# A change to a kernel

A Trainium2 kernel in raw Bass. Each change is traced through the code before it is run; then its result is given, and at the end why.

## The inputs

From the reference program:

~~~python
D_MODEL = 1024
BATCH = 1
SEQ = 256
DEPTH = 1
MEM_LEN = 256
W_A = D_MODEL
A_CONV = 3
W_B = D_MODEL
B_CONV = 31
X_HEADS = 4
X_HEAD_DIM = D_MODEL // X_HEADS
W_X = X_HEADS * X_HEAD_DIM
N_BRANCH = 3
N_IN = 3 * W_A + 2 * W_B + W_X + N_BRANCH * D_MODEL
SPLITS = [W_A, 2 * W_A, 3 * W_A, 3 * W_A + 2 * W_B, 3 * W_A + 2 * W_B + W_X]
N_GROUPS = 4
EXPERTS_PER_GROUP = 8
N_EXPERTS = N_GROUPS * EXPERTS_PER_GROUP
TOP_K_IN_GROUP = 2
D_FF_EXPERT = D_MODEL // 2
EPS = 1e-6
kernel_name = "hybrid_gated_conv_xattn_hmoe"
_drawn_inputs = setup_inputs
def setup_inputs(seed: int = 0) -> dict:
    key = jax.random.key(seed)
    ks = jax.random.split(key, 26)
    f32 = jnp.float32
    nrm = lambda k, shape, scale: jax.random.normal(k, shape, f32) * scale
    L, D = DEPTH, D_MODEL
    return {
        "x": nrm(ks[0], (BATCH, SEQ, D), 1.0),
        "mem": nrm(ks[1], (BATCH, MEM_LEN, D), 1.0),
        "mix_norm_g": 1.0 + nrm(ks[2], (L, D), 0.02),
        "mem_norm_g": 1.0 + nrm(ks[3], (L, D), 0.02),
        "w_in": nrm(ks[4], (L, D, N_IN), D ** -0.5),
        "b_gate": nrm(ks[5], (L, N_BRANCH * D), 0.02),
        "conv_a_w": nrm(ks[6], (L, A_CONV, W_A), A_CONV ** -0.5),
        "w_out_a": nrm(ks[7], (L, W_A, D), W_A ** -0.5),
        "b_glu": nrm(ks[8], (L, 2 * W_B), 0.02),
        "conv_b_w": nrm(ks[9], (L, B_CONV, W_B), B_CONV ** -0.5),
        "conv_b_b": nrm(ks[10], (L, W_B), 0.02),
        "ln_b_g": 1.0 + nrm(ks[11], (L, W_B), 0.02),
        "ln_b_b": nrm(ks[12], (L, W_B), 0.02),
        "w_out_b": nrm(ks[13], (L, W_B, D), W_B ** -0.5),
        "b_out_b": nrm(ks[14], (L, D), 0.02),
        "w_kv": nrm(ks[15], (L, D, 2 * W_X), D ** -0.5),
        "w_out_x": nrm(ks[16], (L, W_X, D), W_X ** -0.5),
        "w_o": nrm(ks[17], (L, D, D), D ** -0.5),
        "ffn_norm_g": 1.0 + nrm(ks[18], (L, D), 0.02),
        "w_group": nrm(ks[19], (L, D, N_GROUPS), D ** -0.5),
        "b_group": nrm(ks[20], (L, N_GROUPS), 0.01),
        "w_router": nrm(ks[21], (L, D, N_EXPERTS), D ** -0.5),
        "b_router": nrm(ks[22], (L, N_EXPERTS), 0.01),
        "w_gate_up": nrm(ks[23], (L, N_EXPERTS, D, 2 * D_FF_EXPERT), D ** -0.5),
        "w_down": nrm(ks[24], (L, N_EXPERTS, D_FF_EXPERT, D), D_FF_EXPERT ** -0.5),
        "final_norm_g": 1.0 + nrm(ks[25], (D,), 0.02),
    }
def setup_inputs(seed=0):
    import zlib
    import numpy as np
    out = dict(_drawn_inputs(seed))
    spreads = {}
    factors = {'mem_norm_g': 8.0,
     'b_gate': 5.542,
     'b_glu': 2.888,
     'conv_b_b': 2.955,
     'ln_b_g': 28.153,
     'ln_b_b': 24.594,
     'b_out_b': 19.254,
     'b_group': 50.04,
     'b_router': 36.1,
     'final_norm_g': 7.851,
     'ffn_norm_g': 6.869}
    for name, (base, spread) in spreads.items():
        noise = np.random.default_rng([zlib.crc32(name.encode()), seed]).standard_normal(out[name].shape)
        drawn = base * np.exp(spread * noise) if base else spread * noise
        out[name] = jnp.asarray(drawn.astype(out[name].dtype))
    for name, factor in factors.items():
        out[name] = (out[name] * factor).astype(out[name].dtype)
    return out
~~~

## The kernel

This version passes the check below. Parts that the changes do not touch are left out, as marked.

~~~python
import concourse.bass as bass
from concourse import mybir
from contextlib import ExitStack
D = 1024
T = 256
P = 128
KT = D // P
TT = T // P
HEADS = 4
HEAD_DIM = D // HEADS
TAPS_A = 3
TAPS_B = 31
GROUPS = 4
EPG = 8
E = GROUPS * EPG
FF = 512
EPS = 1e-6
SLOTS = 64
MAX_ROUNDS = T // SLOTS
PAIRS = E // 2
TURNS = PAIRS // 2
# ... lines 22 to 39 left out
for _name, _n in (("ident", P), ("ones", P), ("before", P), ("fold", SLOTS), ("slot_row", P), ("desc_g", GROUPS), ("desc_e", E)):
# ... lines 41 to 67 left out
AX = mybir.AxisListType
def hybrid_moe_kernel(nc, x, mem, w_dense, w_experts, w_route, cols, rows, consts, out):
    ctx = ExitStack()
    with ctx:
# ... lines 72 to 89 left out
        xeT = at("xeT", A0, [2, KT, 2, 2 * SLOTS], r32)
# ... lines 91 to 103 left out
        hT = at("hT", B0, [4, 2, 2 * SLOTS], r32)
        y_hi = at("y_hi", B0 + 4 * KB, [D], r32)
        y_lo = [at("y_lo0", A0 + 28 * KB, [FF], r32), at("y_lo1", B0 + 30 * KB, [FF], r32)]
        last_hT = at("last_hT", A0, [4, 2, 2 * SLOTS], r32)
        last_y = at("last_y", A0 + 8 * KB, [2, D], r32)
        gu_sb = at("gu_sb", B0 + 24 * KB, [2 * FF])
        silu_sb = at("silu_sb", B0 + 28 * KB, [4, 2, SLOTS])
# ... lines 111 to 113 left out
        pick2 = at("pick2", S0, [2, TT, 3 * SLOTS], bf16)
        ident_bf = at("ident_bf", S0 + 2 * KB, [P], bf16)
        fold2 = at("fold2", S0 + 2 * KB + 256, [2, SLOTS])
# ... lines 117 to 134 left out
        rank_tab = at("rank_tab", S4, [TT, (MAX_ROUNDS + 1) * PAIRS, 2])
        S5 = S4 + 4 * TT * (MAX_ROUNDS + 1) * PAIRS * 2
        comb = at("comb", S5, [TT, PAIRS, WEIGHT_COLS], bf16)
        S6 = S5 + (2 * TT * PAIRS * WEIGHT_COLS + 63) // 64 * 64
        stat = at("stat", S6, [24])
        slot_sums = at("slot_sums", S6 + 96, [2, 3])
        loops = at("loops", S6 + 128, [2], i32)
        either_bf = at("either_bf", S6 + 192, [TT, PAIRS], bf16)
        before_bf = at("before_bf", S6 + 256, [P], bf16)
        ones_bf = at("ones_bf", S6 + 512, [P], bf16)
        ps = ctx.enter_context(nc.psum_tensor("ps", [P, 8, 512], f32))
        def c_(name):
            return cst[:, CST[name][0]:CST[name][1]]
        ident, ones, before, fold = c_("ident"), c_("ones"), c_("before"), c_("fold")
        def vec(name, c, k=0):
            a = COL[name] + k * KT + c
            return col[:, a:a + 1]
        def sem(name):
            return ctx.enter_context(nc.semaphore(name))
        first_quarter_loaded, second_quarter_loaded, third_half_loaded = map(
            sem, ("first_quarter_loaded", "second_quarter_loaded", "third_half_loaded"))
        first_quarter_lo = sem("first_quarter_lo")
        raw_loaded = [sem(f"raw_loaded{s}") for s in range(RAW)]
        hi_made, lo_made, half_used = sem("hi_made"), sem("lo_made"), sem("half_used")
        bank_free = [sem(f"bank_free{b}") for b in range(RING)]
        mem_loaded, cst_loaded, col_loaded = map(sem, ("mem_loaded", "cst_loaded", "col_loaded"))
        wr_loaded, ffn_loaded, final_loaded, xagain_loaded = map(sem, ("wr_loaded", "ffn_loaded", "final_loaded", "xagain_loaded"))
        fill_ready = sem("fill_ready")
        x_tile_loaded = [sem("x_tile0_loaded"), sem("x_tile1_loaded")]
        sumsq, meansq, root, scaled, xT_turned, x_hi, x_lo = map(sem, ("sumsq", "meansq", "root", "scaled", "xT_turned", "x_hi", "x_lo"))
        memT_turned, mem_hi, mem_lo = map(sem, ("memT_turned", "mem_hi", "mem_lo"))
        glu_value, glu_gate, u_ready = map(sem, ("glu_value", "glu_gate", "u_ready"))
        a_value, a_cv, a_prod, a_hi, a_lo = map(sem, ("a_value", "a_cv", "a_prod", "a_hi", "a_lo"))
        gate_made, merged_a, merged_x, merged_all, merged_hi, merged_lo = map(
            sem, ("gate_made", "merged_a", "merged_x", "merged_all", "merged_hi", "merged_lo"))
        q_made, k_made, v_made = map(sem, ("q_made", "k_made", "v_made"))
        scored, score_max, exps, prob_made, probs_turned, probsT_made, attended, att_hi, att_lo = map(
            sem, ("scored", "score_max", "exps", "prob_made", "probs_turned", "probsT_made", "attended", "att_hi", "att_lo"))
        conv_step, ln_sum, ln_centred, ln_square, ln_sumsq, ln_var, ln_root, ln_scaled, b_silu, b_hi, b_lo = map(
            sem, ("conv_step", "ln_sum", "ln_centred", "ln_square", "ln_sumsq", "ln_var", "ln_root", "ln_scaled", "b_silu", "b_hi", "b_lo"))
        x2_made, z_made, z_part0, z_rest, z_part1, z_part2, zT_turned, zT_made, logits_done = map(
            sem, ("x2_made", "z_made", "z_part0", "z_rest", "z_part1", "z_part2", "zT_turned", "zT_made", "logits_done"))
# ... lines 177 to 182 stand in the diff
        fold2_made, gate_folded, up_folded = map(sem, ("fold2_made", "gate_folded", "up_folded"))
        silu_made, h_made, h_hi, h_lo = map(sem, ("silu_made", "h_made", "h_hi", "h_lo"))
        y_rest = sem("y_rest")
        rank_consts, rounds_made, first_gathered, first_xeT_hi, first_xeT_made = map(
            sem, ("rank_consts", "rounds_made", "first_gathered", "first_xeT_hi", "first_xeT_made"))
        y_hi_made, y_lo_made, combined = map(sem, ("y_hi_made", "y_lo_made", "combined"))
        sumsq3, out_made, stored = map(sem, ("sumsq3", "out_made", "stored"))
        last_hi, last_lo, last_down, weighed, last_rstd, out1_made = map(
            sem, ("last_hi", "last_lo", "last_down", "weighed", "last_rstd", "out1_made"))
        ident_made, w_o_done, inverses, pool_chain = map(sem, ("ident_made", "w_o_done", "inverses", "pool_chain"))
        dve_chain, warm_ready, warm_used = map(sem, ("dve_chain", "warm_ready", "warm_used"))
        ln_mean_made, ln_rstd_made, conv_summed, squares_summed = map(
            sem, ("ln_mean_made", "ln_rstd_made", "conv_summed", "squares_summed"))
        X2_BANK = (6, 0, 1, 0)
        LOGIT_BANK = (7, 6)
        Y = [ps[:, b, :] for b in range(4)]
        G0, G1 = ps[:, 4, :], ps[:, 5, :]
        DN = [ps[:, 6, :], ps[:, 7, :]]
        def sums(t):
            return ps[:, 2 * t:2 * t + 2, :].rearrange("p a b -> p (a b)")
        def raw_slot(u):
            return (u + 2) % RAW_DENSE, u // RAW_DENSE
        RAW_BASE = [0] * RAW
        for u in range(N_UNITS):
            RAW_BASE[raw_slot(u)[0]] += 1
        def expert_slot(m):
            return (m + 4) % RAW
        def raw_flat(slot, h):
            return raw[:, slot, h * HALF:(h + 1) * HALF]
        def raw_half(slot, h):
            return raw_flat(slot, h).rearrange("p (a b) -> p a b", b=T)
        def conv_half(buf, N):
            return buf[:, N % CONV, :].rearrange("p (a b) -> p a b", b=T)
        def expert_half(buf, N):
            fourth = hi_last if buf is hi else lo_last
            return fourth[:, :] if N % (CONV + 1) == CONV else buf[:, N % (CONV + 1), :]
        NL = GROUPS + E
        R, route_at = {}, 0
        for name, n in (("logit", NL), ("g_max", 0), ("m1", 0), ("m2", 0), ("low", 0), ("diff", 0), ("p_g", 0),
                        ("w1", 0), ("w2", 0), ("g_exp", GROUPS), ("g_hot", GROUPS), ("e_masked", E), ("e1", E),
                        ("e2", E), ("tmp", E), ("member", E), ("weight", E), ("scale", E), ("total", PAIRS)):
# ... lines 224 to 230 left out
        def gathered_view():
            return ps[:, 6:8, :].rearrange("p a (c x s) -> p (a c) x s", x=2, s=SLOTS)
        FIRST_GATHER = ((0, 2, 4), (2, 4, 6), (4, 8, 7))
        def first_gathered_view(piece):
            c0, c1, bank = FIRST_GATHER[piece]
            return ps[:, bank, 0:(c1 - c0) * 2 * SLOTS].rearrange("p (c x s) -> p c x s", x=2, s=SLOTS)
        block = ctx.enter_context(nc.Block())
        @block.sync
        def _(sp):
# ... lines 240 to 281 left out
            with sp.Fori(1, TURNS) as j:
                turn_loads(j, j, j - 1)
            sp.wait_ge(loops_made, 1)
            last_turn = nc.sync.value_load(loops[0:1, 0:1], min_val=TURNS - 1, max_val=MAX_ROUNDS * TURNS - 1)
            with sp.If(last_turn > TURNS - 1):
                with sp.Fori(TURNS, last_turn + 1) as j:
                    turn_loads(j, j % TURNS, (j + (TURNS - 1)) % TURNS)
            for q in (4, 5):
                sp.wait_ge(lo_made, 2 * STEP * last_turn + lo_of(q + 6))
                load(expert_slot(q + 6), 1, TURNS - 1, q)
            sp.wait_ge(lo_made, 2 * STEP * last_turn + (DENSE + 18))
            sp.dma_start(raw[:, 0, 0:D], rows[1:2, :].to_broadcast([P, D])).then_inc(final_loaded, 16)
            for t, g, made, count in ((0, 0, out1_made, 1), (0, 1, out_made, 1), (1, 1, out_made, 2)):
                sp.wait_ge(made, count)
                sp.dma_start(out[t * P:(t + 1) * P, g * 512:(g + 1) * 512],
                             x3[:, t, g * 512:(g + 1) * 512]).then_inc(stored, 16)
            sp.wait_ge(stored, 16 * 2 * TT)
        @block.gpsimd
        def _(pool):
            for i in range(4):
                pool.wait_ge(glu_value, i + 1)
                pool.wait_ge(glu_gate, i + 1)
                nc.gpsimd.tensor_tensor(u_sb[:, 2 * i:2 * i + 2, :], u_sb[:, 2 * i:2 * i + 2, :],
                                        gate[:, 2 * i:2 * i + 2, :], ALU.mult).then_inc(u_ready, 1)
            pool_steps = [0]
            def pool_link(ins):
                pool_steps[0] += 1
                ins.then_inc(pool_chain, 1)
                pool.wait_ge(pool_chain, pool_steps[0])
            w1, w2, diff, p_g = R["w1"], R["w2"], R["diff"], R["p_g"]
            def three_parts(values, columns, done):
                for k in range(2):
                    pool_link(nc.gpsimd.tensor_copy(columns(k), values))
                    pool_link(nc.gpsimd.tensor_tensor(values, values, columns(k), ALU.subtract))
                nc.gpsimd.tensor_copy(columns(2), values).then_inc(done, 1)
            rstd_t = stat[:, 20:22]
            scale, total, weight = R["scale"], R["total"], R["weight"]
            pool.wait_ge(member_made, 1)
            pool_link(nc.gpsimd.tensor_tensor(scale, R["member"], wide(rstd_t, E), ALU.mult))
            scale_columns = comb[:, :, :, 3:9].rearrange("p t q (x k) -> p t x q k", x=2)
            three_parts(scale.rearrange("p t (x q) -> p t x q", x=2), lambda k: scale_columns[:, :, :, :, k], comb_made)
            pool.wait_ge(inverses, 2)
            pool_link(nc.gpsimd.tensor_tensor(w1, w1, p_g, ALU.mult))
            pool_link(nc.gpsimd.tensor_tensor(w1, w1, rstd_t, ALU.mult))
            pool_link(nc.gpsimd.tensor_tensor(w2, diff, w1, ALU.mult))
            pool_link(nc.gpsimd.tensor_tensor(weight, R["e1"], wide(w1, E), ALU.mult))
            pool_link(nc.gpsimd.tensor_tensor(R["tmp"], R["e2"], wide(w2, E), ALU.mult))
# ... lines 329 to 334 stand in the diff
            ins.then_inc(rounds_made, 1)
        def stage_of(n):
            name = UNITS[n // 2][0]
            g = UNITS[n // 2][2] % D // 512
            return name, 2 * g + n % 2
        @block.scalar
        def _(act):
            def make_hi(N, slot, loaded, h):
                if N == 2:
                    act.wait_ge(third_half_loaded, 16)
                else:
                    act.wait_ge(raw_loaded[slot], loaded)
                if N >= CONV:
                    act.wait_ge(half_used, N - (CONV - 1))
                return nc.scalar.activation(conv_half(hi, N), raw_half(slot, h), ACT.Copy)
            def dense_hi(N):
                if N < DENSE:
                    slot, before_ = raw_slot(N // 2)
                    make_hi(N, slot, 16 * (before_ + 1), N % 2).then_inc(hi_made, 1)
                else:
                    m = (N - DENSE) // 2
                    slot = expert_slot(m)
                    make_hi(N, slot, 16 * (RAW_BASE[slot] + 1 + m // RAW), N % 2).then_inc(hi_made, 1)
            act.wait_ge(warm_ready, 1)
            nc.scalar.activation(stat[:, 23:24], stat[:, 23:24], ACT.Sqrt).then_inc(warm_used, 1)
            for t in range(TT):
                act.wait_ge(x_tile_loaded[t], 16)
                nc.scalar.activation(conv[:, 4 * t:4 * t + 4, :].rearrange("p a b -> p (a b)"), x_sb[:, t, :],
                                     ACT.Square, accum_out=stat[:, t:t + 1]).then_inc(sumsq, 1)
                act.wait_ge(meansq, t + 1)
                nc.scalar.activation(stat[:, 6 + t:7 + t], stat[:, 4 + t:5 + t], ACT.Sqrt).then_inc(root, 1)
            act.wait_ge(col_loaded, 16)
            for c in range(KT):
                act.wait_ge(xT_turned, c // 2 + 1)
                nc.scalar.activation(inA[:, 0, c, :], ps[:, 4 + c // 2, (c % 2) * T:(c % 2 + 1) * T], ACT.Copy,
# ... lines 370 to 420 left out
            def expert_xeT(i, par):
                act.wait_ge(gathered, i)
                nc.scalar.activation(xeT[:, par, :, :, 0:SLOTS], gathered_view(), ACT.Copy).then_inc(xeT_hi, 1)
# ... lines 424 to 464 left out
            for n in range(DENSE):
                name, q4 = stage_of(n)
                bank, b = ps[:, n % RING, :], n % RING
                two = slice(2 * q4, 2 * q4 + 2)
# ... lines 469 to 545 left out
            for piece, (c0, c1, _) in enumerate(FIRST_GATHER):
                act.wait_ge(first_gathered, piece + 1)
                nc.scalar.activation(xeT[:, 0, c0:c1, :, 0:SLOTS], first_gathered_view(piece), ACT.Copy).then_inc(first_xeT_hi, 1)
            act.wait_ge(x2_made, 4)
            expert_hi(0, 0, 3)
            def first_slots_again(i, par):
                act.wait_ge(pick_made, i + 1)
                nc.scalar.activation(pick2[:, par, :, 2 * SLOTS:3 * SLOTS], pick2[:, par, :, 0:SLOTS],
# ... lines 554 to 561 left out
            def hT_hi(count, hT=hT):
                act.wait_ge(h_made, count)
                nc.scalar.activation(hT[:, :, :, 0:SLOTS], h_sb[:, :, :, :], ACT.Copy).then_inc(h_hi, 1)
            def slot_folds(i, par):
                act.wait_ge(slot_sums_made, i + 1)
                for x in range(2):
                    last = nc.scalar.activation(fold2[:, x, :], fold, ACT.Copy, scale=slot_sums[:, par, 1 + x:2 + x])
                last.then_inc(fold2_made, 1)
            def step(j, r, turn_before=None):
                last_pair = turn_before is not None and r == 1
                start = isinstance(j, int) and j == 0 and r == 0
                i = 2 * j + r
                at_half = 0 if start else STEP * r - 4
                used = 2 * STEP * j + (DENSE + at_half)
                def more(*halves):
                    for k in halves:
                        expert_hi(j, at_half, k)
                if start:
                    first_slots_again(0, 0)
                    more(4, 5, 6)
                else:
                    more(2)
                    if not isinstance(j, int):
                        y_out(used)
                    more(3)
                    if not isinstance(j, int):
                        y_out_lo(i - 1 if turn_before is None else 2 * turn_before + (r + 1))
                    more(4, 5)
                    act.wait_ge(half_used, used)
                    hT_hi(i)
                    more(6)
                more(7)
                act.wait_ge(half_used, used + 4)
                if not start:
                    act.wait_ge(gate_folded, i)
# ... lines 597 to 603 stand in the diff
                    expert_xeT(i + 1, (r + 1) % 2)
                    first_slots_again(i + 1, (r + 1) % 2)
                act.wait_ge(slotted, i + 1)
                nc.scalar.activation(put_parts[:, r, :], G0[:, 0:PUT_AT + T], ACT.Copy).then_inc(put_made, 1)
                if start:
                    more(8)
                    slot_folds(i, r)
                    more(9)
                else:
                    more(9)
                    slot_folds(i, r)
                    more(10)
                act.wait_ge(half_used, used + 8)
                act.wait_ge(slot_sums_made, i + 1)
                if not start:
                    act.wait_ge(up_folded, i)
                nc.scalar.activation(gu_sb[:, FF:2 * FF], G1, ACT.Copy, scale=slot_sums[:, r, 0:1]).then_inc(up_out, 1)
                if not start and not last_pair:
                    more(11)
                act.wait_ge(gate_folded, i + 1)
                if not start:
                    act.wait_ge(h_lo, i)
                nc.scalar.activation(silu_sb[:, :, :, :].rearrange("p f x s -> p (f x s)"), G0, ACT.Silu).then_inc(silu_made, 1)
                if last_pair:
                    more(11)
                    hT_hi(i + 1, last_hT)
                if not start:
                    more(12, 13)
            step(0, 0)
            step(0, 1)
            act.wait_ge(loops_made, 1)
            last_turn = nc.scalar.value_load(loops[0:1, 0:1], min_val=TURNS - 1, max_val=MAX_ROUNDS * TURNS - 1)
            turn_before = nc.scalar.value_load(loops[0:1, 1:2], min_val=TURNS - 2, max_val=MAX_ROUNDS * TURNS - 2)
            with act.Fori(1, last_turn) as j:
# ... lines 638 to 675 left out
        def _(dve):
            chain = [0]
            def link(ins):
                chain[0] += 1
                ins.then_inc(dve_chain, 1)
                dve.wait_ge(dve_chain, chain[0])
# ... lines 682 to 691 left out
            def rstd(sums, mean, rooted, r):
                roots[0] += 1
                nc.vector.tensor_scalar(stat[:, mean:mean + 2], stat[:, sums:sums + 2], 1.0 / D, EPS,
                                        ALU.mult, ALU.add).then_inc(meansq, 1)
                dve.wait_ge(root, roots[0])
                link(nc.vector.reciprocal(stat[:, r:r + 2], stat[:, rooted:rooted + 2]))
            nc.vector.memset(stat[:, 23:24], 1.0).then_inc(warm_ready, 1)
            nc.vector.memset(fill_bf[:, :], 0.0).then_inc(fill_ready, 1)
            for t in range(TT):
                dve.wait_ge(sumsq, t + 1)
                roots[0] += 1
                nc.vector.tensor_scalar(stat[:, 4 + t:5 + t], stat[:, t:t + 1], 1.0 / D, EPS,
                                        ALU.mult, ALU.add).then_inc(meansq, 1)
                dve.wait_ge(root, roots[0])
                link(nc.vector.reciprocal(stat[:, 20 + t:21 + t], stat[:, 6 + t:7 + t]))
# ... lines 707 to 709 left out
            for quarter, ks in enumerate((slice(0, KT // 2), slice(KT // 2, KT))):
# ... lines 711 to 736 left out
            def softmax_max(h):
# ... lines 738 to 741 left out
                link(nc.vector.tensor_reduce(m, ps[:, 6 + h % 2, :].rearrange("p (t m) -> p t m", t=TT), AX.X,
                                             ALU.max, negate=True))
                nc.vector.tensor_scalar(m, m, HEAD_DIM ** -0.5, None, ALU.mult).then_inc(score_max, 1)
            def softmax_norm(h):
                dve.wait_ge(exps, 2 * h + 2)
                s = 16 + 2 * (h % 2)
                link(nc.vector.reciprocal(stat[:, s:s + 2], stat[:, s:s + 2]))
# ... lines 749 to 758 left out
            def conv_taps(count):
                for s in range(conv_done[0], min(conv_done[0] + count, TAPS_B * KT)):
                    shift, c = s // KT, s % KT
                    w = vec("conv_b", c, TAPS_B - 1 - shift)
                    if shift == 0:
                        dve.wait_ge(u_ready, c // 2 + 1)
                        nc.vector.tensor_scalar(conv[:, c, :], u_sb[:, c, :], w, vec("conv_b_b", c), ALU.mult,
                                                ALU.add).then_inc(conv_step, 1)
                    else:
                        dve.wait_ge(conv_step, s - KT + 1)
                        nc.vector.scalar_tensor_tensor(conv[:, c, shift:T], u_sb[:, c, 0:T - shift], w,
                                                       conv[:, c, shift:T], ALU.mult, ALU.add).then_inc(conv_step, 1)
# ... lines 771 to 775 left out
            def conv_sum():
                dve.wait_ge(conv_step, TAPS_B * KT)
                nc.vector.tensor_reduce(ln_rstd[:, :], over_tiles(conv[:, :, :]), AX.X, ALU.add).then_inc(conv_summed, 1)
            def square_sum():
                dve.wait_ge(ln_square, 2)
                dve.wait_ge(ln_centred, 2)
                nc.vector.tensor_reduce(ln_mean[:, :], over_tiles(u_sb[:, :, :]), AX.X, ALU.add).then_inc(squares_summed, 1)
# ... lines 783 to 789 left out
            def ln_variance():
                dve.wait_ge(ln_sumsq, 1)
                nc.vector.tensor_scalar(ln_rstd[:, :], ps[:, 7, 0:T], 1.0 / D, EPS, ALU.mult, ALU.add).then_inc(ln_var, 1)
# ... lines 793 to 804 left out
            def z_scaled(g, t):
                dve.wait_ge(ffn_loaded, 16)
                dve.wait_ge(x2_made, 2 * g + t + 1)
                half_row = slice(g * 512, (g + 1) * 512)
                nc.vector.tensor_tensor(z_sb[:, t, half_row], x2[:, t, half_row], ffn_row[:, half_row], ALU.mult).then_inc(z_made, 1)
            def z_remainder(g, t):
                dve.wait_ge(z_made, 2 * g + t + 1)
                dve.wait_ge(z_part0, 2 * g + t + 1)
                half_row = slice(g * 512, (g + 1) * 512)
                nc.vector.tensor_tensor(z_sb[:, t, half_row], z_sb[:, t, half_row], z_parts[:, 0, t, half_row],
                                        ALU.subtract).then_inc(z_rest, 1)
            def z_third(g, t):
                dve.wait_ge(z_rest, 2 * g + t + 1)
                dve.wait_ge(z_part1, 2 * g + t + 1)
                half_row = slice(g * 512, (g + 1) * 512)
# ... lines 820 to 836 left out
            for n in range(DENSE):
# ... lines 838 to 841 left out
                two = slice(2 * q4, 2 * q4 + 2)
                if name in ("a_c", "a_b", "out_a", "out_x", "out_b"):
                    dve.wait_ge(half_used, n + 1)
                if name == "a_c":
# ... lines 846 to 852 left out
                    for shift in range(1, TAPS_A):
                        for c in (2 * q4, 2 * q4 + 1):
                            dve.wait_ge(a_cv, 2 * TAPS_A * q4 + 2 * (shift - 1) + c % 2 + 1)
                            nc.vector.scalar_tensor_tensor(gate[:, c, shift:T], a_mid[:, c, 0:T - shift],
                                                           vec("conv_a", c, TAPS_A - 1 - shift),
                                                           gate[:, c, shift:T], ALU.mult, ALU.add).then_inc(a_cv, 1)
# ... lines 859 to 868 left out
                elif name == "out_x":
                    dve.wait_ge(gate_made, 4 + q4 + 1)
                    link(nc.vector.tensor_tensor(part[:, :, :], bank2, gate[:, two, :], ALU.mult))
                    dve.sem_inc(bank_free[b], 1)
                    nc.vector.tensor_tensor(merged[:, two, :], merged[:, two, :], part[:, :, :], ALU.add).then_inc(merged_x, 1)
                    dve.wait_ge(merged_x, q4 + 1)
                elif name == "out_b":
                    dve.wait_ge(gate_made, 8 + q4 + 1)
                    for k in range(2):
                        c = 2 * q4 + k
                        link(nc.vector.scalar_tensor_tensor(part[:, k, :], bank2[:, k, :], vec("b_out", c),
                                                            gate[:, c, :], ALU.add, ALU.mult))
                    dve.sem_inc(bank_free[b], 1)
                    nc.vector.tensor_tensor(merged[:, two, :], merged[:, two, :], part[:, :, :], ALU.add).then_inc(merged_all, 1)
                elif name == "w_o" and n % 2 == 1:
# ... lines 884 to 886 left out
                    for t in range(TT):
# ... lines 888 to 898 left out
                        nc.vector.tensor_tensor(x2[:, t, 512 * g:512 * g + 512], ps[:, (n - 1 + t) % RING, :],
                                                x_again[:, t, 512 * g:512 * g + 512], ALU.add).then_inc(x2_made, 1)
# ... lines 901 to 930 left out
            link(nc.vector.tensor_reduce(stat[:, 8:10], stat[:, 0:4].rearrange("p (t g) -> p t g", g=2), AX.X, ALU.add))
            roots[0] += 1
            nc.vector.tensor_scalar(stat[:, 4:6], stat[:, 8:10], 1.0 / D, EPS, ALU.mult, ALU.add).then_inc(meansq, 1)
            z_third(0, 1)
            dve.wait_ge(root, roots[0])
            link(nc.vector.reciprocal(stat[:, 20:22], stat[:, 6:8]))
# ... lines 937 to 940 left out
            def first_hot(hot, values, top, desc):
                link(nc.vector.tensor_reduce(top, values, AX.X, ALU.max))
                nc.vector.scalar_tensor_tensor(hot[:, 0, :], values[:, 0, :], top[:, 0:1], desc, ALU.is_equal, ALU.mult)
                link(nc.vector.scalar_tensor_tensor(hot[:, 1, :], values[:, 1, :], top[:, 1:2], desc, ALU.is_equal,
                                                    ALU.mult))
                link(nc.vector.tensor_reduce(low, hot, AX.X, ALU.max))
# ... lines 947 to 949 left out
            nc.vector.scalar_tensor_tensor(logit[:, 0, :], ps[:, LOGIT_BANK[0], 0:NL], stat[:, 20:21], br, ALU.mult, ALU.add)
            link(nc.vector.scalar_tensor_tensor(logit[:, 1, :], ps[:, LOGIT_BANK[1], 0:NL], stat[:, 21:22], br, ALU.mult, ALU.add))
# ... lines 952 to 954 left out
            link(is_low(g_hot, 1, GROUPS))
            link(nc.vector.tensor_scalar(g_hot, g_hot, -1.0, BIG, ALU.add, ALU.mult))
            for t in range(TT):
                ins = nc.vector.tensor_tensor(e_masked[:, t, :].rearrange("p (g e) -> p g e", e=EPG),
                                              logit[:, t, GROUPS:NL].rearrange("p (g e) -> p g e", e=EPG),
                                              g_hot[:, t, :].rearrange("p (g o) -> p g o", o=1).to_broadcast([P, GROUPS, EPG]),
                                              ALU.add)
            link(ins)
            first_hot(e1, e_masked, m1, c_("desc_e"))
            is_low(e1, 0, E)
            link(is_low(e1, 1, E))
            link(nc.vector.scalar_tensor_tensor(e_masked, e1, -4.0 * BIG, e_masked, ALU.mult, ALU.add))
            first_hot(e2, e_masked, m2, c_("desc_e"))
            nc.vector.tensor_tensor(diff, m2, m1, ALU.subtract).then_inc(route_for_exp, 1)
            is_low(e2, 0, E)
            link(is_low(e2, 1, E))
            link(nc.vector.tensor_tensor(member, e1, e2, ALU.add))
            nc.vector.tensor_tensor(either_bf[:, :, :], member[:, :, 0:PAIRS], member[:, :, PAIRS:E], ALU.add).then_inc(member_made, 1)
            def xeT_lo(i, par):
                dve.wait_ge(xeT_hi, i)
                nc.vector.tensor_tensor(xeT[:, par, :, :, SLOTS:2 * SLOTS], gathered_view(),
                                        xeT[:, par, :, :, 0:SLOTS].bitcast(f32), ALU.subtract).then_inc(xeT_made, 1)
            def make_pick(par, q):
                slots = c_("slot_row")[:, 0:SLOTS].rearrange("p (t x s) -> p t x s", t=1, x=1).to_broadcast([P, TT, 2, SLOTS])
                of_slot = rank_tab[:, :, q, :].rearrange("p t o (x c) -> p t (o x) c", c=1).to_broadcast([P, TT, 2, SLOTS])
                both = pick2[:, par, :, 0:2 * SLOTS].rearrange("p t (x s) -> p t x s", s=SLOTS)
                nc.vector.tensor_tensor(both, slots, of_slot, ALU.is_equal).then_inc(pick_made, 1)
            dve.wait_ge(route_exp, 1)
            link(nc.vector.tensor_reduce(p_g, g_exp, AX.X, ALU.add))
            nc.vector.reciprocal(p_g, p_g).then_inc(inverses, 1)
            dve.wait_ge(ranked, 1)
            rk = ps[:, 5, 0:2 * PAIRS].rearrange("p (t e) -> p t e", e=PAIRS)
            for x, of in enumerate((member[:, :, 0:PAIRS], member[:, :, PAIRS:E])):
                ins = nc.vector.scalar_tensor_tensor(rank_tab[:, :, 0:PAIRS, x], rk, 1.0, of, ALU.add, ALU.mult)
            ins.then_inc(rank_made, 1)
            dve.wait_ge(rank_made, 1)
            make_pick(0, slice(0, 1))
            dve.wait_ge(route_exp, 2)
            link(nc.vector.tensor_scalar(w1, diff, 1.0, None, ALU.add))
# ... lines 994 to 1016 stand in the diff
                                        put_parts[:, par, 0:WEIGHT_COLS].bitcast(f32).rearrange("p (v k) -> p v k", k=3),
                                        AX.X, ALU.add).then_inc(slot_sums_made, 1)
            def hT_lo(count, hT=hT):
                dve.wait_ge(h_made, count)
                dve.wait_ge(h_hi, count)
                nc.vector.tensor_tensor(hT[:, :, :, SLOTS:2 * SLOTS], h_sb[:, :, :, :], hT[:, :, :, 0:SLOTS].bitcast(f32),
                                        ALU.subtract).then_inc(h_lo, 1)
            def y_out_lo(g, bank, done):
                nc.vector.tensor_tensor(y_lo[g][:, :], bank, y_hi[:, g * 512:(g + 1) * 512].bitcast(f32),
                                        ALU.subtract).then_inc(done, 1)
            def step(j, r, last_turn_=False):
                first = isinstance(j, int)
                last_pair = last_turn_ and r == 1
                i = 2 * j + r
                start = first and i == 0
                at_half = 0 if start else STEP * r - 4
                def more(*halves):
                    for k in halves:
                        expert_lo(j, at_half, k)
                if start:
                    more(4, 5, 6, 7)
                else:
                    more(2, 3)
                    more(4, 5, 6, 7, 8)
                if not last_pair:
                    xeT_lo(i + 1, (r + 1) % 2)
                slot_weights(i, r)
                if start:
                    more(8)
                else:
                    hT_lo(i)
                more(9)
                if last_pair:
                    more(10)
                elif not start:
                    more(10, 11)
                if not last_turn_:
                    dve.wait_ge(slotted, i + 1)
                    make_pick(r, slice(r + 2, r + 3) if first else bass.ds(2 * j + (r + 2), 1))
# ... lines 1056 to 1061 left out
                up = G1[:, 0:4 * SLOTS].rearrange("p (f o s) -> p f o s", o=1, s=SLOTS).to_broadcast([P, 4, 2, SLOTS])
# ... lines 1063 to 1070 left out
            dve.wait_ge(loops_made, 1)
            last_turn = nc.vector.value_load(loops[0:1, 0:1], min_val=TURNS - 1, max_val=MAX_ROUNDS * TURNS - 1)
# ... lines 1073 to 1079 left out
            for g in range(2):
                dve.wait_ge(last_hi, g + 1)
                half_row = slice(g * 512, (g + 1) * 512)
# ... lines 1083 to 1085 left out
            def weigh(t, g):
                half_row = slice(g * 512, (g + 1) * 512)
                dve.wait_ge(sumsq3, 2 * t + g + 1)
                nc.vector.tensor_tensor(x3[:, t, half_row], Y[2 * t + g], raw[:, 0, half_row], ALU.mult).then_inc(weighed, 1)
            def mean_square(t):
                dve.wait_ge(sumsq3, 2 * t + 2)
                link(nc.vector.tensor_reduce(stat[:, 8 + t:9 + t], stat[:, 2 * t:2 * t + 2], AX.X, ALU.add))
                nc.vector.tensor_scalar(stat[:, 4 + t:5 + t], stat[:, 8 + t:9 + t], 1.0 / D, EPS, ALU.mult, ALU.add).then_inc(meansq, 1)
# ... lines 1094 to 1109 left out
        def _(pe):
# ... lines 1111 to 1173 left out
            def contraction(N, acts, tile_done=None):
# ... lines 1175 to 1177 left out
                for t in range(TT):
                    dst = ps[:, (N - h + t) % RING, :]
                    for k in range(4):
                        tok = slice(t * P, (t + 1) * P)
# ... lines 1182 to 1296 left out
            mm(ps[:, 5, 0:PAIRS], before_bf[:, :], either_bf[:, 0, :], start=True, stop=True)
            mm(ps[:, 5, PAIRS:2 * PAIRS], ones_bf[:, :], either_bf[:, 0, :], start=True, stop=False)
            mm(ps[:, 5, PAIRS:2 * PAIRS], before_bf[:, :], either_bf[:, 1, :], start=False, stop=True)
            mm(ps[:, 5, 2 * PAIRS:3 * PAIRS], ones_bf[:, :], either_bf[:, 0, :], start=True, stop=False)
            mm(ps[:, 5, 2 * PAIRS:3 * PAIRS], ones_bf[:, :], either_bf[:, 1, :], start=False, stop=True).then_inc(ranked, 1)
            def first_gather(piece):
                c0, c1, bank = FIRST_GATHER[piece]
                for part_ in range(3):
                    pe.wait_ge((z_part0, z_part1, z_part2)[part_], TT if c1 <= 4 else 2 * TT)
                    for t in range(TT):
                        for c in range(c0, c1):
                            last = mm(ps[:, bank, (c - c0) * 2 * SLOTS:(c - c0 + 1) * 2 * SLOTS],
                                      z_parts[:, part_, t, c * P:(c + 1) * P], pick2[:, 0, t, 0:2 * SLOTS],
# ... lines 1310 to 1312 left out
            def gather(i, par, tiles=range(KT)):
                pe.wait_ge(pick_made, i + 1)
                for c in tiles:
                    dst = ps[:, 6 + c // 4, c % 4 * 2 * SLOTS:(c % 4 + 1) * 2 * SLOTS]
                    for k in range(3 * TT):
                        part_, t = k // TT, k % TT
                        last = mm(dst, z_parts[:, part_, t, c * P:(c + 1) * P],
                                  pick2[:, par, t, 0:2 * SLOTS],
# ... lines 1321 to 1355 left out
                pe.wait_ge(y_hi_made, count)
                for g in range(2):
                    last = mm(DN[g], minus_ident[:, :], y_hi[:, g * 512:(g + 1) * 512], start=False, stop=True,
                              skip_group_check=True)
                last.then_inc(y_rest, 1)
            pe.wait_ge(pick_made, 1)
            for piece in range(3):
                first_gather(piece)
            def step(j, r, q, turn_before=None):
                first = isinstance(j, int)
                last_pair = turn_before is not None and r == 1
                i = 2 * j + r
                pair_before = i - 1 if turn_before is None else 2 * turn_before + (r + 1)
                start = first and i == 0
                at_half = 0 if start else STEP * r - 4
                if not start:
                    pe.wait_ge(xeT_made, i)
                    pe.wait_ge(silu_made, i)
                gate_or_up(j, at_half, 0, r, (1, 1, 2, 2) if start else ())
                if start:
                    pe.wait_ge(first_xeT_made, 3)
                if not first:
                    y_remainder(pair_before)
                gate_or_up(j, at_half, 1, r)
                if not first:
                    pe.wait_ge(put_made, pair_before)
                    pe.wait_ge(y_lo_made, 2 * pair_before)
                    combine(r, (0,))
                gate_or_up(j, at_half, 2, r)
                if not first:
                    combine(r, (1,))
                gate_or_up(j, at_half, 3, r)
                if not last_pair:
                    gather(i + 1, (r + 1) % 2, (0, 1, 2, 3))
# ... lines 1390 to 1396 stand in the diff
                pe.wait_ge(gate_out, i + 1)
                pe.wait_ge(first_again, i + 1)
                def picked(t, x):
                    return pick2[:, r, t, x * SLOTS:(x + 2) * SLOTS]
                for t in range(TT):
                    if start and t == 0:
                        pe.wait_ge(comb_made, 2)
                        pe.wait_ge(ident_made, 1)
                    for x in range(2):
                        mm(G0[:, 0:WEIGHT_COLS], picked(t, x), comb[:, t, q, :].rearrange("p o k -> p (o k)"),
                           start=(t == 0 and x == 0), stop=(t == TT - 1 and x == 1), skip_group_check=True)
                for t in range(TT):
                    for x in range(2):
                        last = mm(G0[:, PUT_AT + t * P:PUT_AT + (t + 1) * P], picked(t, x), ident_bf[:, :],
                                  start=(x == 0), stop=(x == 1), skip_group_check=True)
                last.then_inc(slotted, 1)
                gate_or_up(j, at_half, 5, r)
                gate_or_up(j, at_half, 6, r)
                gate_or_up(j, at_half, 7, r)
                pe.wait_ge(fold2_made, i + 1)
                pe.wait_ge(put_made, i + 1)
                for f in range(FF // P):
                    last = mm(G0[:, f * 2 * SLOTS:(f + 1) * 2 * SLOTS], gu_sb[:, f * P:(f + 1) * P],
                              fold2[:, :, :].rearrange("p x s -> p (x s)"), start=True, stop=True, skip_group_check=True)
                last.then_inc(gate_folded, 1)
                def fold_up():
                    pe.wait_ge(up_out, i + 1)
                    for f in range(FF // P):
                        last = mm(G1[:, f * SLOTS:(f + 1) * SLOTS], gu_sb[:, FF + f * P:FF + (f + 1) * P], fold,
                                  start=True, stop=True, skip_group_check=True)
                    last.then_inc(up_folded, 1)
                if not start:
                    if not last_pair:
                        pe.wait_ge(xeT_made, i + 1)
                    pe.wait_ge(h_lo, i)
                    down(j, at_half, 8, 0)
                    if last_pair:
                        fold_up()
                    down(j, at_half, 9, 0)
                    down(j, at_half, 10, 1)
                    down(j, at_half, 11, 1)
                if not last_pair:
                    fold_up()
            step(0, 0, slice(0, 1))
            step(0, 1, slice(1, 2))
            last_turn = nc.tensor.value_load(loops[0:1, 0:1], min_val=TURNS - 1, max_val=MAX_ROUNDS * TURNS - 1)
            turn_before = nc.tensor.value_load(loops[0:1, 1:2], min_val=TURNS - 2, max_val=MAX_ROUNDS * TURNS - 2)
            with pe.Fori(1, last_turn) as j:
                step(j, 0, bass.ds(j % TURNS * 2, 1))
                step(j, 1, bass.ds(j % TURNS * 2 + 1, 1))
            step(last_turn, 0, slice(PAIRS - 2, PAIRS - 1), turn_before)
            step(last_turn, 1, slice(PAIRS - 1, PAIRS), turn_before)
            def last_down_half(k, x):
                N = DENSE + 2 * STEP - 4 + k
                h = k % 2
                pe.wait_ge(lo_made, 2 * STEP * last_turn + (N + 1))
                for g in range(2):
                    for kt in range(2):
                        for w in (hi, lo):
                            a = kt * D + g * 512
                            last = mm((G0, G1)[g], last_hT[:, 2 * h + kt, x, :], expert_half(w, N)[:, a:a + 512],
                                      start=(k == 0 and kt == 0 and w is hi),
                                      stop=(k == 3 and kt == 1 and w is lo), skip_group_check=True)
                    if k == 3:
                        last.then_inc(last_down, 1)
                if k < 3:
                    last.then_inc(half_used, 1)
            pe.wait_ge(silu_made, 2 * last_turn + 2)
            pe.wait_ge(h_made, 2 * last_turn + 2)
            pe.wait_ge(h_lo, 2 * last_turn + 2)
            last_down_half(0, 0)
            last_down_half(1, 0)
            last_down_half(2, 1)
            y_remainder(2 * last_turn + 1)
            last_down_half(3, 1)
            pe.wait_ge(put_made, 2 * last_turn + 1)
            pe.wait_ge(y_lo_made, 4 * last_turn + 2)
            combine(0)
            pe.wait_ge(put_made, 2 * last_turn + 2)
            for t in range(TT):
                for g in range(2):
                    pe.wait_ge(last_lo, g + 1)
                    for part_ in range(2):
# ... lines 1480 to 1482 left out
def kernel(x, mem, mix_norm_g, mem_norm_g, w_in, b_gate, conv_a_w, w_out_a, b_glu,
# ... lines 1484 to 1496 left out
    put_const("fold", np.concatenate([np.eye(SLOTS), np.eye(SLOTS)]))
    put_const("slot_row", np.arange(P) % SLOTS + 1)
# ... lines 1499 to 1507 left out
    gate_up = np.asarray(w_gate_up[0]).reshape(2, PAIRS, KT, P, 2, FF).transpose(1, 4, 0, 3, 2, 5).reshape(PAIRS, 4, P, UNIT)
    down = np.asarray(w_down[0]).reshape(2, PAIRS, FF // P, P, D).transpose(1, 0, 3, 2, 4).reshape(PAIRS, 2, P, UNIT)
# ... lines 1510 to 1528 left out
~~~

## The check

Each version is built for the chip and then run in the instruction-level simulator with its race detector on. The run must end, and the outputs must be finite and agree with the reference within bounds. A version can fail by a data race, a semaphore race, a deadlock, NaN or inf, wrong values, a read of memory that it has not written, or a refusal by the build. The simulator fills memory that was never written with NaN and refuses most reads of bytes that still belong to an earlier tile.

## Change 1, to the kernel above

~~~diff
--- before.py
+++ after.py
@@ -177,6 +177,7 @@
         route_for_exp, route_exp, member_made, ranked, rank_made = map(
             sem, ("route_for_exp", "route_exp", "member_made", "ranked", "rank_made"))
         loops_made, comb_made = sem("loops_made"), sem("comb_made")
+        most_counted = sem("most_counted")
         first_again = sem("first_again")
         pick_made, put_made, gathered, xeT_hi, xeT_made = map(sem, ("pick_made", "put_made", "gathered", "xeT_hi", "xeT_made"))
         gate_out, up_out, slotted, slot_sums_made = map(sem, ("gate_out", "up_out", "slotted", "slot_sums_made"))
@@ -329,6 +330,14 @@
             pool_link(nc.gpsimd.tensor_tensor(weight, weight, R["tmp"], ALU.add))
             pool_link(nc.gpsimd.tensor_tensor(total, weight[:, :, 0:PAIRS], weight[:, :, PAIRS:E], ALU.add))
             three_parts(total, lambda k: comb[:, :, :, k], comb_made)
+            most, more_turns, further = stat[:, 12:13], stat[:, 13:14], stat[:, 14:15]
+            pool.wait_ge(most_counted, 1)
+            pool_link(nc.gpsimd.tensor_scalar(more_turns, most, float(SLOTS), float(TURNS), ALU.is_gt, ALU.mult))
+            for r in range(2, MAX_ROUNDS):
+                pool_link(nc.gpsimd.tensor_scalar(further, most, float(SLOTS * r), float(TURNS), ALU.is_gt, ALU.mult))
+                pool_link(nc.gpsimd.tensor_tensor(more_turns, more_turns, further, ALU.add))
+            nc.gpsimd.tensor_scalar(loops[:, 1:2], more_turns, float(TURNS - 2), None, ALU.add)
+            nc.gpsimd.tensor_scalar(loops[:, 0:1], more_turns, float(TURNS - 1), None, ALU.add).then_inc(loops_made, 1)
             for r in range(1, MAX_ROUNDS + 1):
                 ins = nc.gpsimd.tensor_scalar(rank_tab[:, :, r * PAIRS:(r + 1) * PAIRS, :], rank_tab[:, :, 0:PAIRS, :],
                                               -float(SLOTS * r), None, ALU.add)
@@ -597,7 +606,7 @@
                 nc.scalar.activation(gu_sb[:, 0:FF], G0, ACT.Copy).then_inc(gate_out, 1)
                 if start:
                     act.wait_ge(comb_made, 2)
-                    act.wait_ge(loops_made, 1)
+                    act.wait_ge(most_counted, 1)
                 else:
                     more(8)
                 if not last_pair:
@@ -994,23 +1003,18 @@
             nc.vector.reciprocal(w1, w1).then_inc(inverses, 1)
             z_third(1, 0)
             z_third(1, 1)
-            make_pick(1, slice(1, 2))
             def first_xeT_lo(piece):
                 c0, c1, _ = FIRST_GATHER[piece]
                 dve.wait_ge(first_xeT_hi, piece + 1)
                 nc.vector.tensor_tensor(xeT[:, 0, c0:c1, :, SLOTS:2 * SLOTS], first_gathered_view(piece),
                                         xeT[:, 0, c0:c1, :, 0:SLOTS].bitcast(f32), ALU.subtract).then_inc(first_xeT_made, 1)
-            for piece in range(3):
-                first_xeT_lo(piece)
+            first_xeT_lo(0)
+            first_xeT_lo(1)
             expert_lo(0, 0, 2)
+            first_xeT_lo(2)
+            make_pick(1, slice(1, 2))
+            nc.vector.tensor_reduce(stat[:, 12:13], ps[:, 5, 2 * PAIRS:3 * PAIRS], AX.X, ALU.max).then_inc(most_counted, 1)
             expert_lo(0, 0, 3)
-            link(nc.vector.tensor_reduce(stat[:, 12:13], ps[:, 5, 2 * PAIRS:3 * PAIRS], AX.X, ALU.max))
-            link(nc.vector.tensor_scalar(stat[:, 13:14], stat[:, 12:13], float(SLOTS), float(TURNS), ALU.is_gt, ALU.mult))
-            for r in range(2, MAX_ROUNDS):
-                link(nc.vector.tensor_scalar(stat[:, 14:15], stat[:, 12:13], float(SLOTS * r), float(TURNS), ALU.is_gt, ALU.mult))
-                link(nc.vector.tensor_tensor(stat[:, 13:14], stat[:, 13:14], stat[:, 14:15], ALU.add))
-            nc.vector.tensor_scalar(loops[:, 1:2], stat[:, 13:14], float(TURNS - 2), None, ALU.add)
-            nc.vector.tensor_scalar(loops[:, 0:1], stat[:, 13:14], float(TURNS - 1), None, ALU.add).then_inc(loops_made, 1)
             def slot_weights(i, par):
                 dve.wait_ge(put_made, i + 1)
                 nc.vector.tensor_reduce(slot_sums[:, par, :],
@@ -1390,7 +1394,7 @@
                 if not start:
                     pe.wait_ge(h_made, i)
                 else:
-                    pe.wait_ge(loops_made, 1)
+                    pe.wait_ge(most_counted, 1)
                 gate_or_up(j, at_half, 4, r)
                 if not last_pair:
                     gather(i + 1, (r + 1) % 2, (4, 5, 6, 7))
~~~

### Trace

1. The hunks in order.
- Hunk 1: a new semaphore `most_counted`.
- Hunk 2 (GpSimd): the loop-count arithmetic arrives here; it reads `stat[:, 12:13]`, writes `stat[:, 13:15]` and `loops[:, 0:2]`, waits on `most_counted`, increments `pool_chain` and `loops_made`.
- Hunk 3 (ScalarE, `start` step): the wait on `loops_made` becomes a wait on `most_counted`.
- Hunk 4 (VectorE): `make_pick(1, ...)` moves behind `first_xeT_lo(2)`; `expert_lo(0, 0, 2)` moves before `first_xeT_lo(2)`; the max over `ps[:, 5, 32:48]` moves before `expert_lo(0, 0, 3)`, loses its `link` and increments `most_counted`; the arithmetic leaves.
- Hunk 5 (TensorE, `start` step): the wait on `loops_made` becomes a wait on `most_counted`.

2. Hunk 2, legality and values. All operands are SBUF (`stat`, `loops`), so the ban on GpSimd touching PSUM is kept; the PSUM read stays on VectorE. `MAX_ROUNDS` = 256/64 = 4, `TURNS` = 8. The loop runs r = 2, 3 with thresholds 128 and 192; the first instruction uses 64. For `most` = 70: `more_turns` = 8, `loops` = (15, 14). For `most` = 256: 24, giving 31 and 30, equal to `max_val` = 4·8−1 and 4·8−2. The arithmetic is carried over unchanged. Whether GpSimd accepts `is_gt` with `mult`, or an fp32 input with an int32 output in `tensor_scalar`, the Trainium skill does not say; the GpSimd code already printed casts only fp32 to bf16 in `tensor_copy`. This stays a small open risk of refusal.

3. Hunk 2, ordering of `stat`. `most` is written by the VectorE reduce carrying `.then_inc(most_counted, 1)` and read after `pool.wait_ge(most_counted, 1)`. Each of the five steps on `more_turns` and `further` goes through `pool_link`, so read-after-write and the rewrite of `further` at r = 3 are behind `pool_chain` waits. Could VectorE later overwrite columns 12 to 14 while GpSimd works? The printed later uses of `stat` are columns 0 to 9 in `mean_square`; `slot_sums` is a separate tensor at `S6 + 96`. The softmax's use of its own `stat` columns lies far earlier in the VectorE stream. No printed line collides there.

4. Hunk 2, the write of `loops[:, 1:2]`. It carries no increment; only the next instruction, the write of `loops[:, 0:1]`, increments `loops_made`. ScalarE and TensorE load `loops[0:1, 1:2]`. Does the increment cover the earlier write? The Trainium skill, GPSIMD Engine Reference, warns that consecutive Pool instructions are no barrier between cores, but each core serves its own 16 partitions in order; both writes to partition 0 come from core 0, and the second completes only when all eight cores have drained. For a reader that waits on `loops_made`, this is closed.

5. Who reads `loops`, and behind which wait?
- Sync: `sp.wait_ge(loops_made, 1)` directly before its `value_load`.
- ScalarE: `act.wait_ge(loops_made, 1)` after `step(0, 1)`, before both loads.
- VectorE: `dve.wait_ge(loops_made, 1)` before its load.
- TensorE: the printed lines run `step(0, 0, ...)`, `step(0, 1, ...)`, then `last_turn = nc.tensor.value_load(loops[0:1, 0:1], ...)` with no wait in between. Its only printed wait on `loops_made` was the one in the `start` step, and hunk 5 replaces it. That wait served two ends: freeing bank 5 and publishing `loops`. `most_counted` serves the first alone.

6. Is TensorE's load ordered after GpSimd's writes by another route? GpSimd's increments in order: `comb_made` reaches 2 at the end of `three_parts(total, ...)`, before the new block; then `pool_chain`, `loops_made`, and after three further `rank_tab` writes of r = 1 to 4, `rounds_made`. TensorE's `pe.wait_ge(comb_made, 2)` is therefore too early. A chain needs some engine to wait on `loops_made` or `rounds_made` and then increment something that TensorE awaits in steps (0,0) or (0,1).
- ScalarE: the old `act.wait_ge(loops_made, 1)` in `start` is replaced too. Its remaining one follows `step(0, 1)`. TensorE's last waits on ScalarE in step i = 1 are `fold2_made` ≥ 2, `put_made` ≥ 2 and `up_out` ≥ 2, all incremented inside ScalarE's `step(0, 1)`, before that wait. No route.
- VectorE: its `loops_made` wait stands after the definition of `step`, next to its own load, as on ScalarE. TensorE at i = 1 waits for `pick_made` ≥ 3 (`gather(2, ...)`), `xeT_made` ≥ 2 and `h_lo` ≥ 1, all made in VectorE's steps i = 0 and 1.
- Sync: its wait follows `sp.Fori(1, TURNS)`; weights that TensorE uses in turn 0 are issued before it.

7. The wait on `rounds_made` is not among the printed lines. What needs it: `make_pick` reads `rank_tab[:, :, q, :]`; in steps i = 0, 1 q is 2 and 3, inside `0:PAIRS`, written by VectorE itself behind `rank_made`. The round tables at q ≥ 16 are reachable only through `bass.ds(2 * j + (r + 2), 1)` in the dynamic loop. The printed part of VectorE's `step`, from its head through `make_pick`, holds no such wait. Lines 1056 to 1070 are left out; the printed lines show no edge from GpSimd's `loops` writes to TensorE's loads. TensorE then reads bytes that GpSimd writes with nothing ordering the two. In time GpSimd is likely done well before, since two expert steps lie between, but that is timing and not an order.

8. Hunks 4 and 5, bank 5. `G1` is `ps[:, 5, :]`; `gate_or_up(..., 4, r)` starts the up half. VectorE's reads of bank 5 are `rk` (behind `ranked`, completed before `rank_made`) and the max; TensorE waits for `most_counted` ≥ 1, which fires on completion of the max. The max itself follows `dve.wait_ge(ranked, 1)`. Closed by hunk 5's line.

9. Hunk 4, the moved `make_pick(1)`. It makes `pick_made` = 2, awaited by `gather(1, ...)` on TensorE and `first_slots_again(1, ...)` on ScalarE. A cycle? It now follows `first_xeT_lo(2)`, which needs `first_xeT_hi` ≥ 3, which needs the three `first_gather` pieces, which need `pick_made` ≥ 1 and the `z_part` counts from `z_third`, all earlier. `gather(1)` comes after `gate_or_up` 3, which needs later `expert_lo` halves, issued after the pick. The chain is acyclic. `expert_lo(0, 0, 2)` before `first_xeT_lo(2)`: its body is left out; on ScalarE the `first_xeT_hi` pieces precede `expert_hi(0, 0, 3)`, so half 2 is made no later than that.

10. Hunk 3. ScalarE's `expert_xeT(1, 1)` reads banks 6 and 7 behind `gathered`; `most_counted` now also follows `first_xeT_lo(2)` and `make_pick(1)` in VectorE's queue. Removing the `link` calls shifts `chain[0]` consistently, since the count is kept in Python. `most_counted` and `loops_made` each have one increment, so neither wait is ambiguous.

11. Weighing. Bank 5, `stat` and the reordered VectorE work close on printed lines. The open fault is step 6: TensorE's `value_load` of `loops` lost its only printed wait, and the writer moved to GpSimd, whose later progress TensorE never observes. It is met at the end of `step(0, 1)` and is unordered on every schedule. A refusal of the GpSimd operand forms would come earlier but has no support. The forecast is a data race on `loops`.

Verdict before the run: it fails with a data race (chance of passing: 30 in 100).

### Result

The version failed with a data race.

~~~text
RaceCondition: Single-core race (core 0)
READ(loops_102) without proper synchronization with prior op WRITE(loops_102) which is Pool instruction #34, but this READ is only synchronized with Pool instructions through #27.
Prior Instruction I-514 :  PL TensorScalarPtr out=[dt.int32@loops_102_set:[[2, 128], [1, 1]]] in=[dt.float32@stat_100_set+13:[[24, 128], [1, 1]], 7] op0=AluOpType.add reverse0=False op1=AluOpType.bypass reverse1=False apply_transpose=False is_tensor_scalar_addr=False is_scalar_tensor_tensor=False is_tensor_tensor_scan=False negate_second_output=False  update:S[loops_made]++1
Current Instruction I-5915 :  PE TensorLoad out=[R[PE_tmp_load_loops_102_5914]] in=[dt.int32@loops_102_set:[[2, 1], [1, 1]]] 
~~~

## Trying a fix

Step 6 found it: instruction I-514 is GpSimd's write of `loops[:, 0:1]` that increments `loops_made`, Pool #34; I-5915 is TensorE's `value_load` of the same element, ordered only through Pool #27. The repair gives TensorE its own wait on `loops_made` before both loads.

~~~diff
--- before.py
+++ after.py
@@ -1444,4 +1444,5 @@
             step(0, 0, slice(0, 1))
             step(0, 1, slice(1, 2))
+            pe.wait_ge(loops_made, 1)
             last_turn = nc.tensor.value_load(loops[0:1, 0:1], min_val=TURNS - 1, max_val=MAX_ROUNDS * TURNS - 1)
             turn_before = nc.tensor.value_load(loops[0:1, 1:2], min_val=TURNS - 2, max_val=MAX_ROUNDS * TURNS - 2)
~~~

The wait puts both TensorE loads behind the completed GpSimd writes, as on the other engines. `loops_made` is incremented once and needs only `most_counted`, which VectorE raises before `step(0, 0)`, so no cycle arises. What remains is a fault hidden behind this one: an order on `rank_tab` or `rounds_made` in left-out lines, or the write of `loops[:, 1:2]`, which carries no increment of its own and relies on GpSimd's order of completion. Chance of passing: 85 in 100.

The patched version passed the check.

The run confirms that the missing order was TensorE's wait on `loops_made`; the patched version was not run on a chip. The patch cures the fault and gives up no hunk of the change. The forecast's "needs only `most_counted`" is too narrow: in GpSimd's queue the increment also follows `member_made` and `inverses` ≥ 2. A wait between TensorE's `step(0, 0, ...)` and `step(0, 1, ...)` would also cover the loads, but earlier than they need. No run tested a hunk alone.

## Why change 1 failed

A reader must be ordered after the writing instruction itself; the message states this rule. In the passing kernel `pe.wait_ge(loops_made, 1)` in the `start` step covered TensorE's loads too.

The Trainium skill, Trainium Architecture — The Big Picture, says that engines synchronize only through semaphores, so the order is missing on a chip too. A wrong trip count needs GpSimd's seven instructions after the `comb_made` copy to be unfinished when TensorE's queue reaches the load, behind the rest of `step(0, 0, ...)` and all of `step(0, 1, ...)`.

The trace in hindsight. Steps 5 and 6 decided it, with the right pair. Step 6 miscounts: "three further `rank_tab` writes of r = 1 to 4" are four writes, from `range(1, MAX_ROUNDS + 1)`; the conclusion does not depend on it. Step 7 left the `rounds_made` wait to left-out lines; the message settles that no route carries TensorE far enough along GpSimd's queue. Its "two expert steps lie between" overstates the margin: TensorE passes `most_counted` and `comb_made` partway through `step(0, 0, ...)`, so less than two steps remain before the load. Step 9 wrongly takes the `z_part` counts to come from `z_third`: that function waits on `z_part1` itself, and on `z_rest`, which follows `z_part0`, so those two come before it; its finding of no cycle stands. Steps 3 and 9 also leaned on left-out code (the softmax's `stat` columns, the body of `expert_lo`); the patched version leaves those places as they were and passed. Step 2's doubt is settled for the build: GpSimd's `is_gt` with `mult` and the fp32 to int32 output were accepted.

To carry over. When a wait is switched to an earlier semaphore, list every later access on that engine that the old wait also covered, `value_load` of loop counts included. Each engine that loads the value needs a route, direct or through other engines, from an increment that comes only once the write is complete.
